# A change to a kernel

A Trainium2 kernel in raw Bass. Each change is traced through the code before it is run; then its result is given, and at the end why.

## The inputs

From the reference program:

~~~python
D_MODEL = 1024
BATCH = 1
SEQ = 1024
DEPTH = 1
DEC_BATCH = 8
DEC_SEQ = 8
PAST_LEN = 256
PAGE_SIZE = 128
HEAD_DIM = 64
N_HEADS = D_MODEL // HEAD_DIM
H_A = (3 * N_HEADS) // 8
G_B = N_HEADS // 4
H_C = N_HEADS - H_A - G_B
W_A = H_A * HEAD_DIM
W_B = G_B * HEAD_DIM
W_C = H_C * HEAD_DIM
MIX_WIDTH = W_A + W_B + W_C
GDN_CONV = 4
GDN_CHUNK = 64
CHUNK = 128
FOX_QBLOCK = 128
D_FF = 2816
FFN_CONV = 3
N_IN = 4 * W_A + 2 * H_A + 2 * W_B + 3 * W_C + H_C
EPS = 1e-6
NEG_INF = -1e30
kernel_name = 'hymba_gdn_gmlp_fox_convffn_step'
~~~

The reference program's inputs, by name, type and shape:

~~~text
x_prompt: float32 [1, 1024, 1024]
x_sample: float32 [8, 8, 1024]
state_gdn_conv: float32 [1, 8, 3, 1152]
state_gdn_S: float32 [1, 8, 6, 64, 64]
cache_fox_k: float32 [1, 20, 128, 6, 64]
cache_fox_v: float32 [1, 20, 128, 6, 64]
cache_fox_logf: float32 [1, 20, 128, 6]
state_ffn_conv: float32 [1, 8, 2, 5632]
page_table: int32 [8, 2]
c_prompt: float32 [1, 1024]
c_sample: float32 [8, 1024]
w_ada: float32 [1, 1024, 6144]
b_ada: float32 [1, 6144]
g_pre_mix: float32 [1, 1024]
g_post_mix: float32 [1, 1024]
g_pre_ffn: float32 [1, 1024]
g_post_ffn: float32 [1, 1024]
w_in: float32 [1, 1024, 3218]
w_out: float32 [1, 1024, 1024]
gdn_conv_w: float32 [1, 4, 1152]
gdn_A_log: float32 [1, 6]
gdn_dt_bias: float32 [1, 6]
gdn_norm_g: float32 [1, 64]
chunk_ln_g: float32 [1, 256]
chunk_ln_b: float32 [1, 256]
chunk_w_s: float32 [1, 4, 128, 128]
chunk_b_s: float32 [1, 4, 128]
fox_f_bias: float32 [1, 6]
w_up: float32 [1, 1024, 5632]
ffn_conv_w: float32 [1, 3, 5632]
w_down: float32 [1, 2816, 1024]
~~~

## The kernel

This version passes the check below. Parts that the changes do not touch are left out, as marked.

~~~python
from contextlib import ExitStack
import concourse.bass as bass
import numpy as np
from concourse import mybir
F32 = mybir.dt.float32
BF16 = mybir.dt.bfloat16
F32R = mybir.dt.float32r
I32 = mybir.dt.int32
ACT = mybir.ActivationFunctionType
ALU = mybir.AluOpType
AX = mybir.AxisListType
P = 128
D = 1024
KD = D // P
SEQ = 1024
NT = SEQ // P
NBATCH = 8
SSEQ = 8
NSAMP = NBATCH * SSEQ
TOK = SEQ + NSAMP
HD = 64
H_A, G_B, H_C = 6, 4, 6
W_A, W_B, W_C = H_A * HD, G_B * HD, H_C * HD
PAIRS = H_A // 2
PAGE = 128
# ... lines 26 to 122 left out
class Chain:
    def __init__(self, eng, sem, base=0):
        self.eng, self.sem, self.base, self.n = eng, sem, base, 0
    def link(self, ins, K=None):
        self.n += 1
        ins.then_inc(self.sem, 1)
        if K:
            wait_apart(self.eng, K, (self.sem, self.base + self.n))
        else:
            self.eng.wait_ge(self.sem, self.base + self.n)
def wait_apart(eng, K, *waits):
    waits = [(sem, n if isinstance(n, int) else eng.snap(eng.to_reg(n))) for sem, n in waits]
    eng.wait_ge(K.cst_in, 32)
    for sem, n in waits:
        eng.wait_ge(sem, n)
def after(eng, sem, n):
    if not (isinstance(n, int) and n <= 0):
        eng.wait_ge(sem, n)
def stage_semaphores(nc, own):
# ... lines 142 to 146 left out
    def sem(name, ahead=0):
        taken.append(nc.alloc_semaphore(name=name))
        if ahead:
            nc.sync.sem_inc(taken[-1], ahead)
        return taken[-1]
# ... lines 152 to 174 left out
def token_projection(nc, ctx, K):
    with ExitStack() as own:
        sem = stage_semaphores(nc, own)
        sb = lambda n, s, d=F32: own.enter_context(nc.sbuf_tensor(n, s, d))
# ... lines 179 to 206 left out
        st = sb("tp_st", [P, 6])
# ... lines 208 to 224 left out
        whi_set, wlo_d, wlo_p, sumsq, ms_set, r_set, xn_set, x_turned, h_set, h_chain, hi_set, lo_set, z_mm, z_out = (
            sem("tp_" + n) for n in ("whi_set wlo_d wlo_p sumsq ms_set r_set xn_set x_turned h_set h_chain hi_set lo_set "
# ... lines 227 to 232 left out
        def weights(s):
            return (wA, wB, wA)[s][:, :, :, 0:TM_PARTS[s][1]]
        @block.sync
        def _(sp):
# ... lines 237 to 239 left out
            def wa_load(g):
                if g not in TURNED:
                    after(sp, comb_out, g - 1)
                    sp.dma_start(br[:, g % 2], K.b_ada[g:g + 1].broadcast_to([NSEQ, 512])).then_inc(br_in[g % 2], 16)
# ... lines 244 to 270 left out
            for dst, src in ((gn[:], K.gn_d.broadcast_to([P, HD])), (lng[:], K.lng_d.broadcast_to([P, W_B])),
                             (lnb[:], K.lnb_d.broadcast_to([P, W_B])), (wsT[:], K.wsT_d), (wsT8[:], K.wsT8_d),
                             (bs[:], K.bs_d)):
                sp.dma_start(dst, src).then_inc(small_in, 16)
# ... lines 275 to 320 left out
        def _(pool):
# ... lines 322 to 324 left out
            def norm(t):
# ... lines 326 to 329 left out
                pool.tensor_tensor(ss[0:n, t % 2, 2:3], ss[0:n, t % 2, 1:2], mhalf[0:n], ALU.pow).then_inc(r_set, 1)
            def tril():
                pool.wait_ge(small_in, 96)
                pool.wait_ge(K.cst_in, 32)
                pool.tensor_tensor(wsT[:], wsT[:], K.tri.unsqueeze(1).broadcast_to([P, G_B, P]), ALU.mult).then_inc(ws_set, 1)
                pool.tensor_tensor(wsT8[:], wsT8[:], K.tri8.unsqueeze(1).broadcast_to([NSAMP, G_B, NSAMP]), ALU.mult)\
                    .then_inc(ws_set, 1)
            def lo(t):
                pool.wait_ge(hi_set, t + 1)
                pool.tensor_tensor(K.h_lo[:, :, cols(t)], hs[:, :, 0:ROWS[t]], K.h_hi[:, :, cols(t)], ALU.subtract).then_inc(lo_set, 1)
# ... lines 340 to 345 left out
            def split(r):
                s, i = r // 4, r % 4
                n = TM_PARTS[s][1]
                pool.wait_ge(whi_set, r + 1)
                pool.tensor_tensor(weights(s)[:, 1, 2 * i:2 * i + 2], raw[:, r % 2, :, 0:n], weights(s)[:, 0, 2 * i:2 * i + 2],
                                   ALU.subtract).then_inc(wlo_p, 1)
# ... lines 352 to 445 left out
        def _(act):
# ... lines 447 to 449 left out
            def norm(t):
# ... lines 451 to 453 left out
                act.wait_ge(r_set, t + 1)
# ... lines 455 to 459 left out
            def split(r):
                s, i = r // 4, r % 4
                n = TM_PARTS[s][1]
                act.wait_ge(raw_in[r % 2], 16 * (r // 2 + 1))
                if s == 2:
                    act.wait_ge(z_mm, NTT)
                act.activation(weights(s)[:, 0, 2 * i:2 * i + 2], raw[:, r % 2, :, 0:n], ACT.Copy).then_inc(whi_set, 1)
            def hi(t):
                act.wait_ge(h_set, t + 1)
                act.activation(K.h_hi[:, :, cols(t)], hs[:, :, 0:ROWS[t]], ACT.Copy).then_inc(hi_set, 1)
# ... lines 470 to 505 left out
        def _(dve):
            ln = Chain(dve, ln_chain)
            oc = Chain(dve, ob_chain)
            def take(g):
                dve.wait_ge(comb_mm, g + 1)
                if g in TURNED:
                    dve.tensor_tensor(modT[:, 4 * g:4 * g + 4, :], psC[:, 0:4 * NSEQ].rearrange("p (c n) -> p c n", c=4),
                                      bT[:, 4 * g:4 * g + 4].unsqueeze(2).broadcast_to([P, 4, NSEQ]), ALU.add).then_inc(comb_out, 1)
# ... lines 514 to 518 left out
            def split(r):
                s, i = r // 4, r % 4
                n = TM_PARTS[s][1]
                dve.wait_ge(whi_set, r + 1)
                dve.tensor_tensor(weights(s)[:, 1, 2 * i:2 * i + 2], raw[:, r % 2, :, 0:n], weights(s)[:, 0, 2 * i:2 * i + 2],
                                  ALU.subtract).then_inc(wlo_d, 1)
            def gains(n):
# ... lines 526 to 528 left out
                dve.scalar_tensor_tensor(K.gain[:, n], modT[:, scale * KD:(scale + 1) * KD, :], 1.0,
                                         K.gpre[:, n, :].unsqueeze(2).broadcast_to([P, KD, NSEQ]), ALU.add, ALU.mult).then_inc(g_done, 1)
                dve.tensor_copy(K.shift[:, n], modT[:, shift * KD:(shift + 1) * KD, :]).then_inc(g_done, 1)
                dve.wait_ge(g_done, 2 * n + 2)
            def h(t):
# ... lines 534 to 538 left out
                else:
                    chain = Chain(dve, h_chain)
                    for n, (o, a, b, op) in enumerate(made):
                        ins = dve.tensor_tensor(o, a, b, op)
# ... lines 543 to 545 left out
            def moments(t):
# ... lines 547 to 549 left out
                dve.bn_aggr(mv[0:n, 0:2], st[0:n]).then_inc(ln_var, 1)
# ... lines 551 to 568 left out
            def gate(t):
# ... lines 570 to 572 left out
                dve.tensor_tensor(g, g, gn[0:n].unsqueeze(1).broadcast_to([n, H_A, HD]), ALU.mult).then_inc(gate_set, 1)
# ... lines 574 to 598 left out
def feature_projection(nc, ctx, K):
    with ExitStack() as own:
        sem = stage_semaphores(nc, own)
        sb = lambda n, s, d=F32: own.enter_context(nc.sbuf_tensor(n, s, d))
# ... lines 603 to 631 left out
        sq_set, n_mm, r_set = sem("fp_sq_set"), sem("fp_n_mm"), sem("fp_r_set")
# ... lines 633 to 641 left out
        def _(sp):
            sp.dma_start(wf[:, 1], K.w_fm_d[1]).then_inc(w_in[1], 16)
            for dst, src in ((prev[:], K.gprev_d), (cw[:], K.gconv_d), (bias[:], K.bias_d), (reset[32:32 + H_A], K.reset_d[0:H_A]),
                             (reset[64:64 + H_A], K.reset_d[H_A:])):
                sp.dma_start(dst, src).then_inc(small_in, 16)
            sp.dma_start(K.vx[:, 0:NT], K.scr_v[0:SEQ].rearrange("(t p) n -> p t n", p=P)).then_inc(v_in, 16)
            sp.dma_start(K.vx[0:NSAMP, NT], K.scr_v[SEQ:TOK]).then_inc(v_in, 16)
            for i in range(FT):
# ... lines 650 to 653 left out
                if i == 1:
                    sp.wait_ge(row_dve, 10)
                    sp.dma_start(K.rows[R_LNB:R_LNB + H_A], logf[0:H_A]).then_inc(row_in, 16)
                    sp.dma_start(K.logf_out, logf[64:64 + H_C]).then_inc(k_out, 16)
                    sp.dma_start(K.scr_nd, K.rows[64:64 + H_C, 0:SEQ]).then_inc(k_out, 16)
                a = i - 3
                if 0 <= a < FT_A:
# ... lines 661 to 664 left out
                    if a < NQK:
                        sp.wait_ge(r_set, 3 * a + 3)
# ... lines 667 to 681 left out
        def _(pe):
            def norm(a, p):
# ... lines 684 to 687 left out
                else:
                    pe.wait_ge(r_set, 3 * a + 1)
# ... lines 690 to 696 left out
            for i in range(FT):
# ... lines 698 to 701 left out
                for kk in range(KD):
# ... lines 703 to 709 left out
                    if 0 <= t <= NT and kk == 1:
                        if t == 0:
                            pe.wait_ge(row_dve, 10)
                            pe.wait_ge(row_in, 32)
                            pe.wait_ge(r_set, 3 * NQK)
# ... lines 715 to 740 left out
            def split(i):
                pool.wait_ge(w_hi_set, i + 1)
                after(pool, fm_mm, i - 1)
                pool.tensor_tensor(w_lo[:, i % 2], K.w_fm_raw if i == 0 else wf[:, i % 2], w_hi[:, i % 2], ALU.subtract)\
                    .then_inc(w_lo_set, 1)
# ... lines 746 to 758 left out
        def _(act):
            act.wait_ge(zero_set, 3)
            def split(i):
                if i == 0:
                    act.wait_ge(K.w_fm_in, 16)
                else:
                    act.wait_ge(w_in[i % 2], 16 * (i // 2 + i % 2))
                after(act, fm_mm, i - 1)
                act.activation(w_hi[:, i % 2], K.w_fm_raw if i == 0 else wf[:, i % 2], ACT.Copy).then_inc(w_hi_set, 1)
            def thirds(dst, bank):
                return ((dst[:, 0:2 * THIRD].rearrange("p (a n) -> p a n", a=2), bank[:, 0:2, 0:THIRD]),
                        (dst[:, 2 * THIRD:SEQ], bank[:, 2, 0:REST]))
# ... lines 771 to 790 left out
            chain = Chain(act, row_act)
# ... lines 792 to 798 left out
            chain.link(act.activation(x[:, SEQ:TOK], sample, ACT.Identity, bias=bias[:, 0:1]))
            act.sem_inc(fm_out, 1)
            chain.link(act.activation(e, x, ACT.Abs))
            chain.link(act.activation(e, e, ACT.Exp, scale=-1.0))
            act.activation(nexpA[32:64], bias[32:64, 1:2], ACT.Exp)
            chain.link(act.activation(e, e, ACT.Ln, bias=1.0))
# ... lines 805 to 829 left out
        def _(dve):
            dve.wait_ge(small_in, 80)
            def conv(i):
                k = i % 2
                chain = Chain(dve, conv_chain, i * 6)
# ... lines 835 to 839 left out
                for tap in range(TAPS_A):
# ... lines 841 to 848 left out
                    if tap < TAPS_A - 1:
                        one.then_inc(conv_chain, 1)
                        chain.n += 1
                        chain.link(two)
                two.then_inc(conv_set, 1)
            def norm(a):
                after(dve, r_out, 16 * a)
                for p, (c, w) in enumerate(PIECES):
                    dve.wait_ge(n_mm, 3 * a + p + 1)
                    dve.tensor_scalar(rb[:, c:c + w], N_BANK[p][0:2, 0:w], EPS, float(HD) if a < PAIRS else 1.0, ALU.add, ALU.mult)\
                        .then_inc(r_set, 1)
            chain = Chain(dve, row_dve)
            x, e = rowx[:], rowe[:]
            r = slice(32, 32 + H_A)
            f = slice(64, 64 + H_C)
            dve.wait_ge(row_act, 4)
            dve.memset(K.rows[96:128, :], 0.0)
            chain.link(dve.scalar_tensor_tensor(K.rows[32:64, :], x[32:64], 0.0, e[32:64], ALU.max, ALU.add))
            chain.link(dve.scalar_tensor_tensor(logf[64:96], x[64:96], 0.0, e[64:96], ALU.min, ALU.subtract))
            chain.link(dve.scalar_tensor_tensor(logf[0:32], x[0:32], 0.0, e[0:32], ALU.min, ALU.subtract))
            chain.link(dve.tensor_scalar(K.rows[32:64, :], K.rows[32:64, :], nexpA[32:64], -1.0, ALU.mult, ALU.mult))
            chain.link(dve.tensor_scalar(K.rows[64:96, :], logf[64:96], -1.0, None, ALU.mult))
            chain.link(dve.tensor_copy(x[32:32 + H_A], K.rows[r, :]))
            chain.link(dve.tensor_copy(x[64:64 + H_C], K.rows[f, :]))
            chain.link(dve.tensor_tensor_scan(K.rows[r, :], reset[r], x[r], 0.0, ALU.mult, ALU.add))
            chain.link(dve.tensor_tensor_scan(K.rows[f, :], reset[f], x[f], 0.0, ALU.mult, ALU.add))
            g = K.rows[r, 0:SEQ].rearrange("p (t n) -> p t n", n=P)
            dve.tensor_tensor(K.rows[96:96 + H_A, 0:SEQ].rearrange("p (t n) -> p t n", n=P),
                              g[:, :, P - 1:P].broadcast_to([H_A, NT, P]), g, ALU.subtract)
            g = K.rows[r, SEQ:TOK].rearrange("p (t n) -> p t n", n=SSEQ)
            chain.link(dve.tensor_tensor(K.rows[96:96 + H_A, SEQ:TOK].rearrange("p (t n) -> p t n", n=SSEQ),
                                         g[:, :, SSEQ - 1:SSEQ].broadcast_to([H_A, NBATCH, SSEQ]), g, ALU.subtract))
# ... lines 881 to 888 left out
def forgetting_attention(nc, ctx, K):
    with ExitStack() as own:
        sem = stage_semaphores(nc, own)
        sb = lambda n, s, d=F32: own.enter_context(nc.sbuf_tensor(n, s, d))
        UNITS = PAIRS * NT
        QC = 2 * P
        nb = sb("fa_nb", [P, 2, 2, SEQ])
# ... lines 896 to 908 stand in the diff
        table = sb("ca_table", [1, NBATCH * NPAGE], I32)
        kp = sb("ca_k", [P, 2, PAIRS, PAST])
        vp = sb("ca_v", [P, 2, NPAGE, W_C])
        vo = sb("ca_vo", [SSEQ, 2, W_C])
        dn = sb("ca_dn", [R, 2, KEYS])
        qb = sb("ca_q", [P, 2, PAIRS, R])
# ... lines 915 to 918 left out
        own48 = sb("ca_own48", [R, NBATCH, SSEQ])
        (table_in, ca_clear, ca_q, own_mm, own_set, ca_dn, ca_s, ca_max, ca_p, ca_dg, ca_t, ca_pt, ca_v, ca_hi, ca_lo) = (
            sem("ca_" + n) for n in "table_in clear q own_mm own_set dn s max p dg t pt v hi lo".split())
        page_in = [sem("ca_page_in0"), sem("ca_page_in1")]
        LOADS = 16 * (3 * NPAGE + 1)
        FIRST = 2
        OUT = 512 - PAIRS * NSAMP
        rows_of = [slice(0, HD), slice(HD, P)]
        free = [(psO[1], rows_of[0]), (psO[0], rows_of[1])]
        groups = []
        for u in range(UNITS):
            for hh in range(2):
                for b in range(0, u % NT + 1, 4):
                    groups.append((u, hh, b, min(4, u % NT + 1 - b)))
        group_of = {g[:3]: n for n, g in enumerate(groups)}
        on_dve = [n % 2 == 1 for n in range(len(groups))]
        done_act = [sum(not d for d in on_dve[:n + 1]) for n in range(len(groups))]
        done_dve = [sum(on_dve[:n + 1]) for n in range(len(groups))]
        block = own.enter_context(nc.Block())
        def transposed(eng, n):
            if on_dve[n]:
                eng.wait_ge(pt_dve, done_dve[n])
            else:
                eng.wait_ge(pt_act, done_act[n])
        def spread(eng, n):
            u, hh, b, size = groups[n]
            q, i = u // 2, u % NT
            eng.wait_ge(t_mm, n + 1)
            if q >= 2:
                eng.wait_ge(pv_mm, 2 * (q - 2) + hh + 1)
            dst, src = pt[:, hh, q % 2, b:b + size, (i % 2) * P:(i % 2 + 1) * P], psT[n % 2][:, 0:size, :]
            if on_dve[n]:
# ... lines 951 to 966 stand in the diff
        def _(sp):
            def decays(j):
                for hh in range(2):
                    after(sp, max_set, 2 * NT * (j - 1))
                    sp.dma_start(nb[:, j % 2, hh], K.scr_nd[2 * j + hh:2 * j + hh + 1].broadcast_to([P, SEQ])).then_inc(nb_in[j % 2], 16)
            def pages(b):
                k, t = b % 2, SEQ + b * SSEQ
                after(sp, ca_v, b - 1)
                for pg in range(NPAGE):
                    v = sp.value_load(table[0:1, b * NPAGE + pg:b * NPAGE + pg + 1], min_val=0, max_val=NPOOL - 1)
                    rows = slice(pg * PAGE, (pg + 1) * PAGE)
                    sp.dma_start(kp[:, k, :, rows], K.ckT[bass.ds(v, 1)].rearrange("a p j n -> (a p) j n")).then_inc(page_in[k], 16)
                    sp.dma_start(vp[:, k, pg, :], K.cv[bass.ds(v, 1)].rearrange("a p n -> (a p) n")).then_inc(page_in[k], 16)
                    src = K.clf[bass.ds(v, 1)].rearrange("a p n -> (a p) n").unsqueeze(1).broadcast_to([H_C, SSEQ, PAGE])
                    sp.dma_start(dn[:, k, rows], src).then_inc(page_in[k], 16)
# ... lines 982 to 984 left out
            sp.wait_ge(table_in, 16)
            pages(0)
            decays(1)
            for b in range(1, NBATCH):
                pages(b)
                if b == 3:
# ... lines 991 to 996 stand in the diff
                t = SEQ + b * SSEQ
                after(pool, ca_s, b - 1)
# ... lines 999 to 1004 stand in the diff
                j, i = u // NT, u % NT
                n = (i + 1) * P
                after(pe, max_set, 2 * u)
                for c in range(0, n, 512):
                    w = min(512, n - c)
                    for hh in range(2):
                        r = rows_of[hh]
                        pe.matmul(psS[hh][:, c:c + w], K.qkc[r, j, i * P:(i + 1) * P], K.qkc[r, PAIRS + j, c:c + w],
                                  start=True, stop=(c + w < n))
                for hh in range(2):
# ... lines 1015 to 1036 stand in the diff
                        last = pe.matmul(psO[hh][rows_of[hh], c:QC], K.vx[:, b, (2 * j + hh) * HD:(2 * j + hh + 1) * HD], pt[:, hh, q % 2, b, c:QC],
                                         start=(b == 0), stop=(b == 2 * m + 1))
                        if b == 2 * m + 1:
                            last.then_inc(pv_mm, 1)
            def scores_c(b):
                pe.wait_ge(page_in[b % 2], LOADS * (b // 2 + 1))
                pe.wait_ge(ca_q, H_C * (b + 1))
                if b == 0:
                    pe.wait_ge(own_set, 1)
                ps = psO[1][0:R]
# ... lines 1047 to 1051 left out
            def turn_c(b):
# ... lines 1053 to 1056 left out
                pe.matmul(psO[1][0:SSEQ, NPAGE * R:(NPAGE + 1) * R], pc[:, PAST:KEYS], dgc[:], start=True, stop=True).then_inc(ca_t, 1)
# ... lines 1058 to 1069 left out
                last.then_inc(ca_v, 1)
            pe.wait_ge(c16_set, 1)
            pe.matmul(psO[1][0:R, 0:NSAMP], K.cst[64:64 + H_C, C_ROW48:C_ROW48 + R], K.rows[64:64 + H_C, SEQ:TOK], start=True, stop=True)\
                .then_inc(own_mm, 1)
            for u in range(UNITS + 2):
                if u < UNITS:
# ... lines 1076 to 1081 stand in the diff
                if 0 <= b < NBATCH:
                    (scores_c, turn_c, values_c)[step](b)
        @block.scalar
        def _(act):
            def exp(u, hh):
# ... lines 1087 to 1093 stand in the diff
            def spread_c(b):
                act.wait_ge(ca_t, b + 1)
                after(act, ca_v, b)
                for ps, rows in free:
                    act.activation(ptc[rows, 0:NPAGE], ps[rows, 0:NPAGE * R].rearrange("p (c r) -> p c r", c=NPAGE), ACT.Copy)\
                        .then_inc(ca_pt, 1)
                act.activation(ptc[0:SSEQ, NPAGE], psO[1][0:SSEQ, NPAGE * R:(NPAGE + 1) * R], ACT.Copy).then_inc(ca_pt, 1)
            for u in range(UNITS + 2):
                before = mine(u - 1, False) if 0 < u <= UNITS else []
                half = len(before) // 2
                for hh in range(2):
                    if u < UNITS:
                        exp(u, hh)
                    for n in (before[:half], before[half:])[hh]:
# ... lines 1108 to 1119 stand in the diff
                    .then_inc(ca_hi, 1)
        @block.vector
        def _(dve):
            dve.tensor_copy(c16[:], K.cst[:, C_ID:C_ID + 2 * P]).then_inc(c16_set, 1)
            chain = Chain(dve, at_chain)
            def maximum(u, hh):
# ... lines 1126 to 1129 left out
                dve.wait_ge(s_mm, 2 * u + hh + 1)
                if u >= 2:
                    dve.wait_ge(t_mm, group_of[u - 2, hh, i_last(u - 2)] + 1)
                chain.link(dve.tensor_tensor_reduce(pb[:, u % 2, hh, 0:n], psS[hh][:, 0:n], nb[:, j % 2, hh, 0:n], 1.0, -3e38,
                                                    ALU.add, ALU.max, st[:, u % 2, hh, 0:1]))
                dve.tensor_scalar(st[:, u % 2, hh, 1:2], st[:, u % 2, hh, 0:1], -1.0, None, ALU.mult).then_inc(max_set, 1)
            def i_last(u):
# ... lines 1137 to 1144 stand in the diff
                dve.tensor_scalar(dn[:, b % 2, PAST:KEYS], own48[:, b], dn[:, b % 2, PAST - 1:PAST], None, ALU.add).then_inc(ca_dn, 1)
            def maximum_c(b):
                dve.wait_ge(ca_dn, b + 1)
                dve.wait_ge(ca_s, b + 1)
                after(dve, ca_t, b)
                chain.link(dve.tensor_tensor_reduce(pc[:], psO[1][0:R, 0:KEYS], dn[:, b % 2], 1.0, -3e38, ALU.add, ALU.max, stc[:, 0:1]))
                dve.tensor_scalar(stc[:, 1:2], stc[:, 0:1], -1.0, None, ALU.mult).then_inc(ca_max, 1)
            def scale_c(b):
                dve.wait_ge(ca_p, b + 1)
                chain.link(dve.reciprocal(stc[:, 3:4], stc[:, 2:3]))
                dve.tensor_scalar(dgc[:], K.ident[0:R, 0:R], stc[:, 3:4], None, ALU.mult).then_inc(ca_dg, 1)
            caus = K.cst[0:R, C_CAUS:C_CAUS + SSEQ].unsqueeze(1).broadcast_to([R, NBATCH, SSEQ])
            dve.wait_ge(own_mm, 1)
            chain.link(dve.tensor_tensor(own48[:], psO[1][0:R, 0:NSAMP].rearrange("p (b s) -> p b s", s=SSEQ), caus, ALU.add))
            dve.sem_inc(own_set, 1)
            one = K.cst[0:R, C_TRI + P - 1:C_TRI + P].broadcast_to([R, PAST])
            for u in range(UNITS + 2):
                b, step = divmod(u - FIRST, 3)
                if u < UNITS:
                    maximum(u, 0)
                    maximum(u, 1)
                if step == 1 and 0 <= b < NBATCH:
                    scale_c(b)
                if 1 <= u <= UNITS:
                    for n in mine(u - 1, True):
                        spread(dve, n)
                if u < UNITS:
# ... lines 1172 to 1179 stand in the diff
                    maximum_c(b)
                if step == 2 and 0 <= b < NBATCH - 1:
                    decay_c(b + 1)
            for e, (ps, rows) in enumerate(free):
                dve.wait_ge(ca_hi, e + 1)
                dve.tensor_tensor(K.h_lo[rows, 5:8, SEQ:TOK], ps[rows, OUT:512].rearrange("p (j t) -> p j t", j=PAIRS),
                                  K.h_hi[rows, 5:8, SEQ:TOK], ALU.subtract).then_inc(ca_lo, 1)
def delta_rule(nc, ctx, K):
    with ExitStack() as own:
        sem = stage_semaphores(nc, own)
        sb = lambda n, s, d=F32: own.enter_context(nc.sbuf_tensor(n, s, d))
# ... lines 1191 to 1194 left out
        GROUP = [[0]] + [[2 * g - 1, 2 * g] for g in range(1, NG)]
# ... lines 1196 to 1213 left out
        T = sb("dr_T", [P, 2, H, P])
        TT = sb("dr_TT", [P, 2, H, P])
        X = sb("dr_X", [P, H, P])
        ot = sb("dr_ot", [P, 2, H, P])
# ... lines 1218 to 1224 left out
        S = sb("dr_S", [P, PAIRS, HD])
# ... lines 1226 to 1229 left out
        bank = [own.enter_context(nc.psum_tensor(f"dr_ps{i}", [P, 512], F32)) for i in range(8)]
# ... lines 1231 to 1240 left out
        (ex_set, ex0_set, x_mm, x_set, y_mm, t_set, tt_set, tt6_set, kq_mm, r_set, r_chain, oq_set, vn_mm, vn_set, s_mm, o_mm,
         s2_set, s_set, osb_set, sq_set, red_set, rn_chain, rn_set, oo_set, og_set, ot_mm, h_set, hh_set) = (
            sem("dr_" + n) for n in ("ex_set ex0_set x_mm x_set y_mm t_set tt_set tt6_set kq_mm r_set r_chain oq_set vn_mm vn_set s_mm "
# ... lines 1244 to 1250 left out
        half = [slice(0, HD), slice(HD, P)]
        group_of = {i: g for g, members in enumerate(GROUP) for i in members}
# ... lines 1253 to 1257 left out
        def substitute(eng, g, first=0, last=15):
            nb = H * blocks(GROUP[g][0]) * len(GROUP[g])
            k = g % 2
            chain = Chain(eng, sub_chain, 30 * g + 2 * first)
            if first == 0:
                eng.wait_ge(m_in[k], sum(16 * len(GROUP[x]) for x in range(k, g + 1, 2)))
                eng.wait_ge(bt_init, 1 + NG)
            m, w = bm[0:nb, k], bt[0:nb, g]
            for r in range(first, last):
# ... lines 1267 to 1269 left out
                chain.link(eng.tensor_tensor(x, m[:, r, r + 1:16].unsqueeze(2).broadcast_to([nb, left, done]),
                                             w[:, r, 0:done].unsqueeze(1).broadcast_to([nb, left, done]), ALU.mult))
                chain.link(eng.tensor_tensor(rest, rest, x, ALU.subtract))
            if last < 15:
                return
            if g >= 2:
                eng.wait_ge(t_out[g - 2], 32)
            eng.tensor_copy(btT[0:nb, k].rearrange("p r c -> p c r"), w).then_inc(sub_set, 1)
        @block.sync
        def _(sp):
# ... lines 1280 to 1304 left out
            def spread(g):
                sp.wait_ge(t_out[g], 32)
                for i in GROUP[g]:
                    n, nb = SIZE[i], blocks(i)
                    for w in range(2):
                        src = K.scr_T[w, i, 0:H * nb].rearrange("(h b) (r c) -> h b r c", h=H, r=16)
                        sp.dma_start(td[0:n, i, w], src.rearrange("h b r c -> (b r) h c")).then_inc(td_in[g], 16)
# ... lines 1312 to 1361 left out
        def _(pool):
# ... lines 1363 to 1371 left out
            def expand(i, w):
                n, nb = SIZE[i], blocks(i)
                dst = (T, TT)[w][0:n, i % 2, :, 0:n].rearrange("p h (b c) -> p h b c", c=16)
                src = td[0:n, i, w].unsqueeze(2).broadcast_to([n, H, nb, 16])
                mask = dc[0:n, D_BD:D_BD + n].rearrange("p (b c) -> p b c", c=16).unsqueeze(1).broadcast_to([n, H, nb, 16])
                pool.wait_ge(td_in[group_of[i]], 32 * len(GROUP[group_of[i]]))
                return pool.tensor_tensor(dst, src, mask, ALU.mult)
            def masked(i, l):
                mask = dc[:, D_LVL + l * P:D_LVL + (l + 1) * P].unsqueeze(1).broadcast_to([P, H, P])
                pool.wait_ge(la_in[i % 3], 32 * (i // 3 + 1))
                pool.tensor_tensor(ot[:, l], la[:, i % 3, 1], mask, ALU.mult).then_inc(ex_set, 1)
# ... lines 1383 to 1416 left out
            for i in range(NP):
                if i:
                    pool.wait_ge(s_set, i)
                    pool.tensor_tensor(S2[:], S[:], K.gl[:, :, i - 1:i].broadcast_to([P, PAIRS, HD]), ALU.mult).then_inc(s2_set, 1)
# ... lines 1421 to 1431 left out
        def _(pe):
# ... lines 1433 to 1540 left out
            def new_values(i):
                n = SIZE[i]
                ps = C[2] if i else C[3]
                pe.wait_ge(r_set, i + 1)
# ... lines 1545 to 1554 left out
            def outputs(i):
# ... lines 1556 to 1558 left out
                if i:
# ... lines 1560 to 1565 left out
                    last.then_inc(s_mm, 1)
# ... lines 1567 to 1646 left out
        def _(act):
            def high(p):
                c, w = PIECES[p]
                act.wait_ge(mix_mm, p + 1)
                if p == 0:
                    act.wait_ge(p_zero, 1)
                act.activation(parts[0:2 * H, c:c + w], mixed_in[p][0:2 * H, 0:w], ACT.Copy).then_inc(p_hi, 1)
                act.wait_ge(p_mid, p + 1)
                act.activation(parts[32:32 + 2 * H, c:c + w], mid[:, 0:w], ACT.Copy).then_inc(p_out, 1)
# ... lines 1656 to 1702 left out
            def mixed(i):
                n, c0 = SIZE[i], START[i]
                act.wait_ge(ot_mm, i + 1)
                act.activation(K.h_hi[:, 0:3, c0:c0 + n], C[0][:, 0:3 * n].rearrange("p (j c) -> p j c", j=3), ACT.Copy).then_inc(hh_set, 1)
                act.activation(K.h_hi[:, 3:5, c0:c0 + n], C[1][:, 0:2 * n].rearrange("p (j c) -> p j c", j=2), ACT.Copy).then_inc(hh_set, 1)
# ... lines 1708 to 1739 left out
        def _(dve):
# ... lines 1741 to 1757 left out
            def split(p):
                c, w = PIECES[p]
                after(dve, p_lo, p)
                dve.wait_ge(p_hi, p + 1)
                dve.tensor_tensor(less[:, 0:w], mixed_in[p][0:2 * H, 0:w], parts[0:2 * H, c:c + w], ALU.subtract).then_inc(p_less, 1)
                dve.wait_ge(p_less, p + 1)
                after(dve, p_out, p)
                dve.tensor_copy(mid[:, 0:w], less[:, 0:w]).then_inc(p_mid, 1)
                dve.wait_ge(p_mid, p + 1)
                dve.tensor_tensor(parts[64:SPLIT, c:c + w], less[:, 0:w], mid[:, 0:w], ALU.subtract).then_inc(p_lo, 1)
# ... lines 1768 to 1771 left out
            def t_of(i, l, g):
# ... lines 1773 to 1775 left out
                dve.tensor_tensor(T[:, i % 2, g::2], T[:, i % 2, g::2], a, ALU.subtract).then_inc(t_set, 1)
                dve.wait_ge(y_mm, 10 * p + 4 * l + 2 * g + 2)
                dve.tensor_tensor(TT[:, i % 2, g::2], TT[:, i % 2, g::2], b, ALU.subtract).then_inc(tt_set, 1)
            def residual(i):
# ... lines 1780 to 1790 left out
                dve.tensor_tensor(R[0:n], bv[0:n, i], R[0:n], ALU.subtract).then_inc(r_set, 1)
# ... lines 1792 to 1810 left out
            def mixed(i):
                n, c0 = SIZE[i], START[i]
                for w, (a, b) in enumerate(((0, 3), (3, 5))):
                    dve.wait_ge(hh_set, 2 * i + w + 1)
                    dve.tensor_tensor(K.h_lo[:, a:b, c0:c0 + n], C[w][:, 0:(b - a) * n].rearrange("p (j c) -> p j c", j=b - a),
                                      K.h_hi[:, a:b, c0:c0 + n], ALU.subtract).then_inc(h_set, 1)
            def state(i):
                dve.wait_ge(s_mm, i)
# ... lines 1819 to 1860 left out
def output_projection(nc, ctx, K):
    with ExitStack() as own:
        sem = stage_semaphores(nc, own)
        sb = lambda n, s, d=F32: own.enter_context(nc.sbuf_tensor(n, s, d))
        NTT = NT + 1
        ROWS = [P] * NT + [NSAMP]
        RAW, FRONT = 4, 3
# ... lines 1868 to 1878 left out
        psO = [own.enter_context(nc.psum_tensor(f"op_psO{i}", [P, D], F32)) for i in range(FRONT)]
# ... lines 1880 to 1890 left out
        def _(sp):
# ... lines 1892 to 1896 left out
            sp.dma_start(gp[:], K.gpost_d[0:1].broadcast_to([P, D])).then_inc(g_in, 16)
            sp.dma_start(gg[:, 0], K.scr[0:1, 2 * D:3 * D].broadcast_to([P, D])).then_inc(g_in, 16)
            for b in range(NBATCH):
                sp.dma_start(gg[b * SSEQ:(b + 1) * SSEQ, 1], K.scr[b + 1:b + 2, 2 * D:3 * D].broadcast_to([SSEQ, D])).then_inc(g_in, 16)
# ... lines 1901 to 1908 left out
        def _(pool):
# ... lines 1910 to 1919 left out
            def lo(t):
                pool.wait_ge(hi_set, t + 1)
                pool.tensor_tensor(K.h_lo[:, :, cols(t)], hf[:, :, 0:ROWS[t]], K.h_hi[:, :, cols(t)], ALU.subtract).then_inc(lo_set, 1)
# ... lines 1923 to 1960 left out
        def _(act):
            def step(t):
                n, k = ROWS[t], t % 2
                act.wait_ge(mm, t + 1)
                act.activation(junk[0:n], psO[t % FRONT][0:n, :], ACT.Square, accum_out=ss[0:n, k, 0:1]).then_inc(sq_set, 1)
# ... lines 1966 to 1971 left out
            def hi(t):
                act.wait_ge(h2_set, t + 1)
                act.activation(K.h_hi[:, :, cols(t)], hf[:, :, 0:ROWS[t]], ACT.Copy).then_inc(hi_set, 1)
# ... lines 1975 to 1985 left out
        def _(dve):
            for kk in range(KD):
                dve.wait_ge(whi_set, kk + 1)
                dve.tensor_tensor(wo[:, 1, kk], raw[:, kk % RAW], wo[:, 0, kk], ALU.subtract).then_inc(wlo_set, 1)
# ... lines 1990 to 1993 left out
            def residual(t):
                n, k = ROWS[t], t % 2
                dve.wait_ge(r_set, t + 1)
# ... lines 1997 to 2003 left out
            def h2(t):
# ... lines 2005 to 2009 left out
                else:
                    chain = Chain(dve, h2_chain)
                    for n, (o, a, b, op) in enumerate(made):
                        ins = dve.tensor_tensor(o, a, b, op)
# ... lines 2014 to 2021 left out
def ffn_up(nc, ctx, K):
    with ExitStack() as own:
        sem = stage_semaphores(nc, own)
        sb = lambda n, s, d=F32: own.enter_context(nc.sbuf_tensor(n, s, d))
# ... lines 2026 to 2189 left out
        def _(pool):
            for k in range(2):
                pool.memset(zp[:, k, 0:TAPS_F - 1], 0.0).then_inc(zero_set, 1)
            def lo(j, o):
                pool.wait_ge(hi_set, split_at(j, o))
                pool.tensor_tensor(w_lo[:, o], block_of(j, o), w_hi[:, o], ALU.subtract).then_inc(lo_set, 1)
            def front_sums(j):
# ... lines 2197 to 2201 left out
                pool.tensor_tensor(sums[:, 1], a11, a21, ALU.subtract).then_inc(s_set, 1)
# ... lines 2203 to 2206 left out
            def middle_sum(j):
                pool.wait_ge(lo_set, split_at(j, S3))
                pool.wait_ge(s_set, 4 * (j - 1) + 2)
                pool.tensor_tensor(sums[:, 1], sums[:, 0], a11, ALU.subtract).then_inc(s_set, 1)
            def back_sum(j):
# ... lines 2212 to 2214 left out
                pool.tensor_tensor(sums[:, 0], a12, sums[:, 1], ALU.subtract).then_inc(s_set, 1)
            def whole(c):
                after(pool, td, 9 * (c - 1) + 5)
                pool.tensor_tensor(tmp[:, 2], K.h_hi[:, HK + c, HALF:TOK], K.h_lo[:, HK + c, HALF:TOK], ALU.add).then_inc(f_set, 1)
                after(pool, td, 9 * (c - 1) + 6)
                pool.tensor_tensor(tmp[:, 3], K.h_hi[:, HK + c, 0:HALF], K.h_lo[:, HK + c, 0:HALF], ALU.add).then_inc(f_set, 1)
            def low4(c):
                pool.wait_ge(th_set, 4 * c + 4)
                pool.tensor_tensor(t_lo[:, T4, c], tmp[:, 7], t_hi[:, T4, c], ALU.subtract).then_inc(l4_set, 1)
# ... lines 2224 to 2281 left out
        def _(act):
# ... lines 2283 to 2297 left out
            def high(c):
                for n, (t, slot) in enumerate(((T1, 4), (T3, 6), (T2, 5), (T4, 7))):
                    act.wait_ge(td, 9 * c + 3 + n)
                    act.activation(t_hi[:, t, c], tmp[:, slot], ACT.Copy).then_inc(th_set, 1)
# ... lines 2302 to 2369 left out
        def _(dve):
            def factors(c):
                f12, f11, f22, f21, t1, t2, t3, t4 = (tmp[:, n] for n in range(8))
                after(dve, td, 9 * c)
                dve.tensor_tensor(f12, K.h_hi[:, c, HALF:TOK], K.h_lo[:, c, HALF:TOK], ALU.add).then_inc(td, 1)
                dve.tensor_tensor(f11, K.h_hi[:, c, 0:HALF], K.h_lo[:, c, 0:HALF], ALU.add).then_inc(td, 1)
                dve.wait_ge(td, 9 * c + 2)
                dve.tensor_tensor(t1, f12, f11, ALU.subtract).then_inc(td, 1)
                dve.wait_ge(f_set, 2 * c + 1)
                dve.tensor_tensor(t3, f22, f12, ALU.subtract).then_inc(td, 1)
                dve.wait_ge(td, 9 * c + 3)
                dve.tensor_tensor(t2, f22, t1, ALU.subtract).then_inc(td, 1)
# ... lines 2382 to 2388 left out
            def conv(j, k):
                i = 2 * j + k
                chain = Chain(dve, chain_s, i * 2)
# ... lines 2392 to 2472 left out
        sem = stage_semaphores(nc, own)
        sb = lambda n, s, d=F32: own.enter_context(nc.sbuf_tensor(n, s, d))
# ... lines 2475 to 2492 left out
        both = sb("fd_both", [P, D])
# ... lines 2494 to 2674 left out
def build(nc, A, O):
    K = Kernel()
    with ExitStack() as ctx:
        sb = lambda stack, n, s, d=F32, side="left": stack.enter_context(nc.sbuf_tensor(n, s, d, side=side))
        sem = lambda n: ctx.enter_context(nc.semaphore(n))
        K.x, K.cT, K.w_ada, K.b_ada, K.b_adaT, K.cst_d, K.gpre_d = A["x"], A["cT"], A["w_ada"], A["b_ada"], A["b_adaT"], A["cst"], A["gpre"]
        K.dcst_d = A["dcst"]
        K.w_tm_d, K.gn_d, K.lng_d, K.lnb_d, K.wsT_d, K.wsT8_d, K.bs_d = (A[n] for n in "w_tm gn lng lnb wsT wsT8 bs".split())
        K.w_fm_d, K.gprev_d, K.gconv_d, K.bias_d, K.reset_d = (A[n] for n in "w_fm gprev gconv bias reset".split())
        K.page_table, K.ckT, K.cv, K.clf, K.s0_d = (A[n] for n in "page_table ckT cv clf s0".split())
        K.w_out_d, K.gpost_d, K.w_up_d, K.fprev_d, K.fconv_d, K.w_down_d = (
            A[n] for n in "w_out gpost w_up fprev fconv w_down".split())
        K.y, K.v_out, K.chunk_v, K.p_gconv, K.s_gconv, K.k_out, K.logf_out, K.p_S, K.s_S, K.p_fconv, K.s_fconv = (
            O[n] for n in "y v chunk_v p_gconv s_gconv k logf p_S s_S p_fconv s_fconv".split())
        K.scr = nc.dram_tensor("scr_mod", (NSEQ, 6 * D), F32).ap()
        K.scr_x = nc.dram_tensor("scr_x1", (TOK, D), F32).ap()
        K.scr_tok = nc.dram_tensor("scr_tok", (TOK, W_A + W_B), F32).ap()
        K.scr_qkv = nc.dram_tensor("scr_qkv", (NT + 1, P, FT_A, P), F32).ap()
        scr_la = nc.dram_tensor("scr_la", (NT + 1, H_A * (P * P + P)), F32).ap()
        scr_lq = nc.dram_tensor("scr_lq", (NT + 1, P, H_A * P), F32).ap()
        K.la_at = lambda i, n, a: (head_squares(scr_la[i], n) if a else
                                   scr_lq[i, 0:n, 0:H_A * n].rearrange("s (h t) -> s h t", t=n))
        K.la_blocks = lambda i, n: diagonal_blocks(scr_la[i], n)
        K.scr_T = nc.dram_tensor("scr_T", (2, NT + 1, 8 * H_A, 256), F32).ap()
        K.scr_v = nc.dram_tensor("scr_v", (TOK, W_C), F32).ap()
        K.scr_nd = nc.dram_tensor("scr_nd", (H_C, SEQ), F32).ap()
        K.scr_y = nc.dram_tensor("scr_y", (KF, P, TOK), F32).ap()
        K.cst_in = sem("cst_in")
        K.y_kept = [sem(f"y_kept{k}") for k in range(2)]
        with ExitStack() as mixer, ExitStack() as up:
            K.h_hi, K.h_lo = (sb(up, n, [P, KD, TOK], F32R) for n in ("h_hi", "h_lo"))
# ... lines 2706 to 2768 left out
    before = lambda s: np.ascontiguousarray(s.reshape(*s.shape[:2], -1, P).transpose(3, 2, 0, 1))
# ... lines 2770 to 2821 left out
~~~

## The check

Each version is built for the chip and then run in the instruction-level simulator with its race detector on. The run must end, and the outputs must be finite and agree with the reference within bounds. A version can fail by a data race, a semaphore race, a deadlock, NaN or inf, wrong values, a read of memory that it has not written, or a refusal by the build. The simulator fills memory that was never written with NaN and refuses most reads of bytes that still belong to an earlier tile. The race detector takes semaphore waits and drains, with what follows from them, as order. Queue order serves between TensorE's matmuls and transposes, except in the row-tile case below; on another engine it does not order a compute instruction's write after an earlier compute instruction's read, whatever the distance. It also counts as data races, when nothing orders them, two engines on one PSUM bank and 32-partition quadrant, reads included; two matmuls from different row tiles of one tiling mode into one bank and quadrant; and two Pool instructions in which different Q7 cores both read or both write the same 16 partitions, the cores being counted from each operand's start partition. A wait on an engine's compute instruction covers its earlier compute instructions. Most reads of SBUF or PSUM bytes last written under another tensor's name are refused, padding included.

## Change 1, to the kernel above

~~~diff
--- before.py
+++ after.py
@@ -896,13 +896,14 @@
         pb = sb("fa_p", [P, 2, 2, SEQ])
         pt = sb("fa_pt", [P, 2, 2, NT, QC])
         st = sb("fa_st", [P, 2, 2, 4])
-        dg = sb("fa_dg", [P, 2, 2, P])
+        bq = sb("fa_bq", [P, QC])
+        ot = sb("fa_ot", [P, QC])
         c16 = sb("fa_c16", [P, 2 * P], BF16)
         psS = [own.enter_context(nc.psum_tensor(f"fa_psS{i}", [P, SEQ], F32)) for i in range(2)]
         psT = [own.enter_context(nc.psum_tensor(f"fa_psT{i}", [P, 4, P], F32)) for i in range(2)]
         psO = [own.enter_context(nc.psum_tensor(f"fa_psO{i}", [P, 512], F32)) for i in range(2)]
-        c16_set, s_mm, at_chain, max_set, p_set, t_mm, pt_act, pt_dve, pv_mm, dg_set, o_act, o_dve = (
-            sem("fa_" + n) for n in "c16_set s_mm at_chain max_set p_set t_mm pt_act pt_dve pv_mm dg_set o_act o_dve".split())
+        c16_set, s_mm, at_chain, max_set, p_set, t_mm, pt_act, pt_dve, pv_mm, r_set, b_mm, bq_set, o_set, o_act, o_lo = (
+            sem("fa_" + n) for n in "c16_set s_mm at_chain max_set p_set t_mm pt_act pt_dve pv_mm r_set b_mm bq_set o_set o_act o_lo".split())
         nb_in = [sem("fa_nb_in0"), sem("fa_nb_in1")]
         R = H_C * SSEQ
         KEYS = PAST + SSEQ
@@ -951,16 +952,9 @@
                 eng.tensor_copy(dst, src).then_inc(pt_dve, 1)
             else:
                 eng.activation(dst, src, ACT.Copy).then_inc(pt_act, 1)
-        def output(eng, q, hh):
+        def mixed(q):
             j, m = q // (NT // 2), q % (NT // 2)
-            at = rows_of[hh], 5 + j, slice(m * QC, (m + 1) * QC)
-            src = psO[hh][rows_of[hh], 0:QC]
-            if eng is nc.scalar:
-                eng.wait_ge(pv_mm, 2 * q + hh + 1)
-                eng.activation(K.h_hi[at], src, ACT.Copy).then_inc(o_act, 1)
-            else:
-                eng.wait_ge(o_act, 2 * q + hh + 1)
-                eng.tensor_tensor(K.h_lo[at], src, K.h_hi[at], ALU.subtract).then_inc(o_dve, 1)
+            return slice(0, P), 5 + j, slice(m * QC, (m + 1) * QC)
         def mine(u, dve):
             return [n for n, g in enumerate(groups) if g[0] == u and on_dve[n] == dve]
         @block.sync
@@ -991,6 +985,9 @@
                     decays(2)
         @block.gpsimd
         def _(pool):
+            def lows(q):
+                pool.wait_ge(o_act, q + 1)
+                pool.tensor_tensor(K.h_lo[mixed(q)], ot[:], K.h_hi[mixed(q)], ALU.subtract).then_inc(o_lo, 1)
             pool.memset(qb[:], 0.0).then_inc(ca_clear, 1)
             pool.wait_ge(ca_clear, 1)
             for b in range(NBATCH):
@@ -999,6 +996,10 @@
                 for h in range(H_C):
                     r = rows_of[h % 2]
                     pool.tensor_copy(qb[r, b % 2, h // 2, h * SSEQ:(h + 1) * SSEQ], K.qkc[r, h // 2, t:t + SSEQ]).then_inc(ca_q, 1)
+                if b:
+                    lows(b - 1)
+            for q in range(NBATCH - 1, UNITS // 2):
+                lows(q)
         @block.tensor
         def _(pe):
             def scores(u):
@@ -1015,22 +1016,29 @@
                     pe.matmul(psS[hh][:, i * P:n], c16[:, 0:P], c16[:, P:2 * P], start=False, stop=True).then_inc(s_mm, 1)
             def turn(u):
                 for hh in range(2):
-                    pe.wait_ge(dg_set, 2 * u + hh + 1)
+                    pe.wait_ge(p_set, 2 * u + hh + 1)
                     for b in range(0, u % NT + 1, 4):
                         n = group_of[u, hh, b]
                         if n >= 2:
                             transposed(pe, n - 2)
                         for x in range(groups[n][3]):
-                            last = pe.matmul(psT[n % 2][:, x, :], pb[:, u % 2, hh, (b + x) * P:(b + x + 1) * P], dg[:, u % 2, hh, :],
-                                             start=True, stop=True)
+                            last = pe.transpose(psT[n % 2][:, x, :], pb[:, u % 2, hh, (b + x) * P:(b + x + 1) * P], K.ident)
                         last.then_inc(t_mm, 1)
+            def weights(u):
+                q, c = u // 2, QC + (u % 2) * P
+                pe.wait_ge(r_set, 2 * u + 2)
+                if u % 2 == 0:
+                    after(pe, bq_set, 2 * q)
+                for hh in range(2):
+                    last = pe.matmul(psO[hh][rows_of[hh], c:c + P], st[:, u % 2, hh, 3:4].broadcast_to([P, HD]), K.ident, start=True, stop=True)
+                last.then_inc(b_mm, 1)
             def values(q):
                 j, m = q // (NT // 2), q % (NT // 2)
                 for hh in range(2):
                     for u in (2 * q, 2 * q + 1):
                         for b in range(0, u % NT + 1, 4):
                             transposed(pe, group_of[u, hh, b])
-                after(pe, o_dve, 2 * q)
+                after(pe, o_set, 2 * q)
                 for b in range(2 * m + 2):
                     c = P if b == 2 * m + 1 else 0
                     for hh in range(2):
@@ -1076,6 +1084,7 @@
                     scores(u)
                 if 1 <= u <= UNITS:
                     turn(u - 1)
+                    weights(u - 1)
                 if u >= 3 and u % 2 == 1:
                     values((u - 3) // 2)
                 b, step = divmod(u - FIRST, 3)
@@ -1087,7 +1096,17 @@
                 n = (u % NT + 1) * P
                 act.wait_ge(max_set, 2 * u + hh + 1)
                 p = pb[:, u % 2, hh, 0:n]
+                if u >= 2:
+                    act.wait_ge(b_mm, u - 1)
                 act.activation(p, p, ACT.Exp, bias=st[:, u % 2, hh, 1:2], accum_out=st[:, u % 2, hh, 2:3]).then_inc(p_set, 1)
+            def spread_w(q):
+                act.wait_ge(b_mm, 2 * q + 2)
+                for hh in range(2):
+                    after(act, o_set, 2 * (q - 1) + hh + 1)
+                    act.activation(bq[rows_of[hh], :], psO[hh][rows_of[hh], QC:2 * QC], ACT.Copy).then_inc(bq_set, 1)
+            def high(q):
+                act.wait_ge(o_set, 2 * q + 2)
+                act.activation(K.h_hi[mixed(q)], ot[:], ACT.Copy).then_inc(o_act, 1)
             def exp_c(b):
                 act.wait_ge(ca_max, b + 1)
                 act.activation(pc[:], pc[:], ACT.Exp, bias=stc[:, 1:2], accum_out=stc[:, 2:3]).then_inc(ca_p, 1)
@@ -1108,12 +1127,14 @@
                         spread(act, n)
                 if (u - FIRST) % 3 == 2 and 0 <= (u - FIRST) // 3 < NBATCH:
                     spread_c((u - FIRST) // 3)
-                if u >= 3 and u % 2 == 1:
-                    output(act, (u - 3) // 2, 0)
-                    output(act, (u - 3) // 2, 1)
+                if u >= 2 and u % 2 == 0:
+                    spread_w((u - 2) // 2)
+                if u >= 4 and u % 2 == 0:
+                    high((u - 4) // 2)
                 b, step = divmod(u - FIRST, 3)
                 if step == 0 and 0 <= b < NBATCH:
                     exp_c(b)
+            high(UNITS // 2 - 1)
             act.wait_ge(ca_v, NBATCH)
             for ps, rows in free:
                 act.activation(K.h_hi[rows, 5:8, SEQ:TOK], ps[rows, OUT:512].rearrange("p (j t) -> p j t", j=PAIRS), ACT.Copy)\
@@ -1137,8 +1158,13 @@
                 return (u % NT) // 4 * 4
             def scale(u, hh):
                 dve.wait_ge(p_set, 2 * u + hh + 1)
-                chain.link(dve.reciprocal(st[:, u % 2, hh, 3:4], st[:, u % 2, hh, 2:3]))
-                dve.tensor_scalar(dg[:, u % 2, hh, :], K.ident, st[:, u % 2, hh, 3:4], None, ALU.mult).then_inc(dg_set, 1)
+                dve.reciprocal(st[:, u % 2, hh, 3:4], st[:, u % 2, hh, 2:3]).then_inc(r_set, 1)
+            def output(q, hh):
+                dve.wait_ge(pv_mm, 2 * q + hh + 1)
+                dve.wait_ge(bq_set, 2 * q + hh + 1)
+                after(dve, o_lo, q)
+                r = rows_of[hh]
+                dve.tensor_tensor(ot[r, :], psO[hh][r, 0:QC], bq[r, :], ALU.mult).then_inc(o_set, 1)
             def decay_c(b):
                 dve.wait_ge(page_in[b % 2], LOADS * (b // 2 + 1))
                 chain.link(dve.tensor_tensor_scan(dn[:, b % 2, 0:PAST], one, dn[:, b % 2, 0:PAST], 0.0, ALU.mult, ALU.subtract))
@@ -1172,8 +1198,8 @@
                     scale(u, 0)
                     scale(u, 1)
                 if u >= 3 and u % 2 == 1:
-                    output(dve, (u - 3) // 2, 0)
-                    output(dve, (u - 3) // 2, 1)
+                    output((u - 3) // 2, 0)
+                    output((u - 3) // 2, 1)
                 if step == 0 and 0 <= b < NBATCH:
                     if b == 0:
                         decay_c(0)
~~~

### Trace

1. The hunks, in order.
- Buffers: `dg` (2048 B per partition) goes; `bq` and `ot` (1024 B each) come. Semaphores `dg_set`, `o_dve` go; `r_set`, `b_mm`, `bq_set`, `o_set`, `o_lo` come.
- `output(eng, …)` is replaced by `mixed(q)`, an index over all 128 partitions of `K.h_hi` and `K.h_lo`.
- Pool gains `lows(q)`: reads `ot`, `K.h_hi`, writes `K.h_lo`, waits `o_act`, raises `o_lo`.
- The Pool loop calls `lows(b - 1)` after batch b's copies, then `lows(7..11)`.
- PE: `turn` waits `p_set` and transposes; the new `weights(u)` writes `psO[hh][rows_of[hh], 256:384]` or `384:512`; `values` waits `o_set`.
- The PE loop calls `weights(u - 1)` after `turn(u - 1)`.
- ACT: `exp` waits `b_mm`; new `spread_w` (psO to `bq`) and `high` (`ot` to `K.h_hi`).
- The ACT loop calls them on even u, and `high(11)` at the end.
- DVE: `scale` is only a reciprocal raising `r_set`; `output(q, hh)` reads `psO[hh][r, 0:QC]` and `bq`, writes `ot`.
- The DVE loop calls the new `output`.

2. Constants and legality. UNITS = 24, QC = 256, R = 48, OUT = 320. SBUF use is unchanged (2048 B out, 2048 B in). Each `psO` is [128, 512] fp32, one 2 KiB bank. Pool touches SBUF only. DVE `output` has one PSUM input, and both its inputs use rows `r`. The transposes write fp32 into fp32 `psT`. The stationary operand of `weights` has a free step of 0; whether that is accepted the Trainium skill does not say, and the declaration of `K.ident` is left out.

3. Program order.
- PE: u=1 weights(0); u=2 weights(1), scores_c(0); u=3 scores(3), turn(2), weights(2), values(0), turn_c(0); u=4 scores(4), turn(3), weights(3).
- DVE u=3: maximum(3,0..1), scale_c(0), spread of group 5, scale(3,0..1), output(0,0), output(0,1).
- ACT: u=2 spread_w(0); u=3 exp(3,·); u=4 spread_w(1), high(0).

4. Do `weights` and the cache path share a bank and quadrant? `weights` uses psO[0] rows 0:64 and psO[1] rows 64:128. The cache path uses `psO[1][0:R]` and `free`, which is psO[1] rows 0:64 and psO[0] rows 64:128. The quadrants are disjoint.

5. Does `start=True` in `weights` break an accumulation? It clears the written-bits of the bank on its quadrants, as the Trainium skill, page "PSUM — Partial Sum Buffer", states, and leaves the data. A whole `values(q)` group is issued with no `weights` inside it, so no open sum loses its bits. `values` writes only columns below 256, so the result of weights(2q+2) in 256:384 survives.

6. Reuse of `st`. weights(u) reads column 3 after `r_set >= 2u+2`. scale(u+2) rewrites it after `p_set`, and exp(u+2) waits `b_mm >= u+1`, which is weights(u). For u=0, exp(2) waits `b_mm >= 1`. That same wait orders the overwrite of column 2 after the reciprocal, since `b_mm` follows `r_set`. Both hazards close on `act.wait_ge(b_mm, u - 1)`.

7. Bank users on the main quadrants, even units. spread_w(0) waits `b_mm >= 2`. weights(2) waits `bq_set >= 2`, and values(0) is issued behind that wait. output(0,hh) waits `pv_mm` and `bq_set`. spread_w(1) waits `b_mm >= 4` and `o_set >= hh+1`. weights(4) waits `bq_set >= 4`, which follows `o_set >= 2`, so it is behind output(0). Every such pair has a semaphore.

8. Odd units: is weights(3) ordered with output(0)? weights(3) writes `psO[0][0:64, 384:512]` and `psO[1][64:128, 384:512]`; output(0,hh) reads columns 0:256 of the same banks and rows. PE's waits between values(0) and weights(3) are these:
- scores(4): `max_set >= 8`, from maximum(3,1), before output(0) on DVE.
- turn(3): `p_set >= 7, 8`, from exp(3), which waits `max_set` 7 and 8 and `b_mm >= 2`.
- turn(3), groups 6 and 7: `transposed` of group 4 (ACT, u=3) and group 5 (DVE, u=3, before `scale`).
- weights(3): `r_set >= 8`, from scale(3,1), the DVE instruction just before output(0,0). The `bq_set` wait stands under `if u % 2 == 0` and is skipped.
- turn_c(0): its waits are left out; the diff does not touch those lines, so they cannot name the new `o_set`. DVE's next increment after output(0,1) is in maximum(4,0), which needs scores(4), issued after turn_c(0).

No wait makes weights(3) follow output(0). In the other direction, output(0) waits `pv_mm` 1 and 2, `bq_set` 1 and 2, all raised before weights(3). The Trainium skill, page "PSUM — Partial Sum Buffer", says a different address in the same bank and quadrant still collides, and the check counts two engines there as a race. The pattern repeats: weights(11) against output(4), and last weights(23) at PE u=24, with `r_set >= 48`, against output(10) at DVE u=23. This is an unordered TensorE write and VectorE read.

9. `ot` and `bq`. output(q) rewrites `ot` after `o_lo >= q`; lows(q-1) followed `o_act >= q`, so both readers are done. high(q) waits `o_set >= 2q+2`, when both halves of `ot` are written. `bq` is rewritten after `o_set >= 2(q-1)+hh+1` and first read after `bq_set`. Nothing is read unwritten.

10. Neighbours on Pool. The copies with `r = slice(64, 128)` start at partition 64, so counted from the start core 0 reads partitions 64 to 79. lows(0) starts at partition 0, so core 4 reads partitions 64 to 79. lows(0) waits only `o_act >= 1`, from high(0) at ACT u=4, while `ca_q >= 12` is first awaited by scores_c(1) at PE u=5. Under the check's Q7 rule this pair, if it applies across different tensors, is a second unordered one of the same kind.

11. Deadlock through Pool? output(q) needs lows(q-1), which follows the copies of batch q, which need `ca_s >= q-1`. For q=1 there is no wait. For q=7, at DVE u=17, scores_c(5) is needed, at PE u=17 after values(7). PE's waits there include `max_set >= 34`, `r_set >= 34`, `o_set >= 14` and `ca_q >= 36`, all raised before output(7). Conversely the copies of batch b follow lows(b-2), needing high(b-2) at ACT u=2b, ahead of scores_c(b) at u=3b+2. The tail has high(10) at u=24, output(11) at u=25, then `high(11)`; `o_act` reaches 12. No cycle forms.

12. Values. weights gives out[m, n] = 1/sum of query n on all 64 rows, even units in columns 0:128 of `bq` and odd units in 128:256, matching the `(i % 2) * P` columns of `pt`. The normalisation moves after the product and is arithmetically the same.

13. Weighing. The bank conflict of step 8 lacks an ordering on every schedule and is first reached at weights(3) against output(0). The Pool pair of step 10 arises at about the same point and is also a data race. A build refusal of the broadcast stationary operand would come earlier, but nothing printed supports it. The forecast is a data race on `psO`.

Verdict before the run: it fails with a data race (chance of passing: 4 in 100).

### Result

The version failed with a data race.

~~~text
PsumBankConflict: PSUM bank conflict (core 0): PE WRITE(fa_psO0) and the earlier DVE READ(fa_psO0) both use PSUM bank 6, partitions 0-31, and nothing orders them: the earlier instruction is DVE instruction #328 and engine PE is only synchronized with DVE instructions through #327.
Prior Instruction I-5725 : DVE TensorTensor wait:S[fa_bq_set]>=1 out=[dt.float32@fa_ot_set:[[256, 64], [1, 256]]] in=[dt.float32@fa_psO0_set:[[512, 64], [1, 256]], dt.float32@fa_bq_set:[[256, 64], [1, 256]]] op=AluOpType.mult  update:S[fa_o_set]++1
Current Instruction I-4323 :  PE Matmult wait:S[fa_r_set]>=8 out=[dt.float32@fa_psO0_set+384:[[512, 64], [1, 128]]] in=[dt.float32@cst_set:[[937, 128], [1, 128]], dt.float32@fa_st_set+11:[[16, 128], [0, 64]]] start_tensor_calc=True stop_tensor_calc=True tile_size=(128, 64) tile_position=(0, 0) 
~~~

## Trying a fix

Step 8 found it: weights(3), waiting `r_set` >= 8, writes `fa_psO0` against output(0), DVE #328. Odd `weights` must await `o_set`. Step 10's Pool pair needs waits both ways. Likewise values(11) has no `weights` wait ordering it after spread_w(11)'s bank read; `values` must await `bq_set`.

~~~diff
--- before.py
+++ after.py
@@ -988,4 +988,5 @@
             def lows(q):
                 pool.wait_ge(o_act, q + 1)
+                pool.wait_ge(ca_q, H_C * min(q + 2, NBATCH))
                 pool.tensor_tensor(K.h_lo[mixed(q)], ot[:], K.h_hi[mixed(q)], ALU.subtract).then_inc(o_lo, 1)
             pool.memset(qb[:], 0.0).then_inc(ca_clear, 1)
@@ -994,4 +995,5 @@
                 t = SEQ + b * SSEQ
                 after(pool, ca_s, b - 1)
+                after(pool, o_lo, b - 1)
                 for h in range(H_C):
                     r = rows_of[h % 2]
@@ -1030,4 +1032,6 @@
                 if u % 2 == 0:
                     after(pe, bq_set, 2 * q)
+                else:
+                    after(pe, o_set, 2 * q)
                 for hh in range(2):
                     last = pe.matmul(psO[hh][rows_of[hh], c:c + P], st[:, u % 2, hh, 3:4].broadcast_to([P, HD]), K.ident, start=True, stop=True)
@@ -1040,4 +1044,5 @@
                             transposed(pe, group_of[u, hh, b])
                 after(pe, o_set, 2 * q)
+                pe.wait_ge(bq_set, 2 * q + 2)
                 for b in range(2 * m + 2):
                     c = P if b == 2 * m + 1 else 0
~~~

Weights(2q+1) now follows output(q-1), which needs values(q-1) and earlier work, and for output(7) also scores_c(5) at PE u=17, still ahead of weights(17) at u=18, so no cycle forms. The `values` wait needs spread_w(q), fed by weights already issued. Pool awaits only its own earlier instructions: 12 copies before lows(0), at most 48 later, and `o_lo` >= b-1 before batch b. The main risk is a conflict involving left-out lines, above all in the cache path; the printed orderings make a pass likely. Chance of passing: 87 in 100.

The patched version passed the check.

The patch cures the reported race on every odd unit that lacked the order, and the outputs agree; it was not run on a chip. It gives up the overlap of odd `weights` with the previous `output`, and of Pool's copies with `lows`. The Pool waits and the `bq_set` wait in `values` were not tested alone, so neither fault behind them is proven by a run. For units with `u % 8` of 5 or 7, `turn` already supplied the `o_set` order.

## Why change 1 failed

The Trainium skill, page "PSUM — Partial Sum Buffer", has the rule: two engines on one bank and quadrant collide even at disjoint columns. That page reports error 1004 and wrong reads when the accesses overlap in time, so a chip would be exposed too (not run). In the original kernel the printed PE code wrote these rows only in `values`, behind `after(pe, o_dve, 2 * q)`.

The trace in hindsight. One example in step 8 is false: `weights(23)` against `output(10)` is ordered. Unit 23 has groups 68 to 71, and for group 71 `turn(23)` waits with `transposed` for group 69, which DVE spreads at u=24, after `output(10)` at u=23. Units with `u % 8` below 4 have one group per half, so `turn(3)` has no such wait.

Step 8 still decided it, by listing PE's waits before `weights(3)`. Steps 4 and 8 rested partly on left-out lines of the cache path; the message settles the doubt about `turn_c(0)`. Step 11 assumed one `ca_s` increment per `scores_c`, a line that is left out.

The last sentence of step 7, that every such pair has a semaphore, is false for `values(11)`. The step covers `values(q)` through the wait in `weights(2q+2)`, issued just before it, but there is no `weights(24)`: u=25 is past the last `weights` call. By the printed lines nothing else orders it after `spread_w(11)`.

The doubt of steps 2 and 13 is settled for the build, which accepted the broadcast stationary operand. Whether the Pool pair of step 10 would be reported alone was not run.

To carry over. When a new matmul writes spare columns of a PSUM bank that another engine reads or writes in the same 32-partition quadrant, list its waits for each branch of any parity condition. Unless the other engine's access is itself ordered after the matmul, check that one of them follows that access, directly or through another engine's semaphore. An increment from the instruction just before the access is not enough. Check the last round of the loop too, where the call that carried the wait may no longer be made.
